# A change to a kernel

A Trainium2 kernel in Tile. Each change is traced through the code before it is run; then its result is given, and at the end why.

## The inputs

From the reference program:

~~~python
D_MODEL = 1024
BATCH = 1
SEQ = 1024
DEPTH = 2
N_META = 16
D_MIX = 1024
FOURIER_HEADS = 4
FOURIER_HEAD_DIM = 64
D_FOURIER = FOURIER_HEADS * FOURIER_HEAD_DIM
POOL_WINDOWS = (2, 4, 8, 16)
N_POOL_GROUPS = 4
POOL_GROUP_DIM = 64
D_POOL = N_POOL_GROUPS * POOL_GROUP_DIM
MLA_HEADS = 4
QK_NOPE_DIM = 128
QK_ROPE_DIM = 64
V_HEAD_DIM = 128
D_ATTN = MLA_HEADS * V_HEAD_DIM
Q_LORA_RANK = 384
KV_LORA_RANK = 256
ROPE_THETA = 10000.0
QUERY_BLOCK = 128
NORM_EPS = 1e-6
IN_SIZES = (D_FOURIER, D_FOURIER, D_POOL, D_POOL, Q_LORA_RANK, KV_LORA_RANK, QK_ROPE_DIM, D_ATTN)
D_IN = 2 * D_FOURIER + 2 * D_POOL + Q_LORA_RANK + KV_LORA_RANK + QK_ROPE_DIM + D_ATTN
kernel_name = "hymba_fnet_pool_mla_encoder"
_drawn_inputs = setup_inputs
def setup_inputs(seed: int = 0) -> dict:
    key = jax.random.key(seed)
    ks = jax.random.split(key, 13)
    f32 = jnp.float32
    nrm = lambda k, shape, fan: jax.random.normal(k, shape, f32) * (fan ** -0.5)
    return {
        "x": jax.random.normal(ks[0], (BATCH, SEQ, D_MODEL), f32),
        "meta_tokens": jax.random.normal(ks[1], (N_META, D_MODEL), f32),
        "norm_w": 1.0 + 0.02 * jax.random.normal(ks[2], (DEPTH, D_MODEL), f32),
        "w_in": nrm(ks[3], (DEPTH, D_MODEL, D_IN), D_MODEL),
        "fourier_w": nrm(ks[4], (DEPTH, FOURIER_HEADS, FOURIER_HEAD_DIM, FOURIER_HEAD_DIM), FOURIER_HEAD_DIM),
        "pool_w": nrm(ks[5], (DEPTH, N_POOL_GROUPS, POOL_GROUP_DIM, POOL_GROUP_DIM), POOL_GROUP_DIM),
        "pool_scale": 1.0 + 0.02 * jax.random.normal(ks[6], (DEPTH, D_POOL), f32),
        "q_norm_w": 1.0 + 0.02 * jax.random.normal(ks[7], (DEPTH, Q_LORA_RANK), f32),
        "w_uq": nrm(ks[8], (DEPTH, Q_LORA_RANK, MLA_HEADS * (QK_NOPE_DIM + QK_ROPE_DIM)), Q_LORA_RANK),
        "kv_norm_w": 1.0 + 0.02 * jax.random.normal(ks[9], (DEPTH, KV_LORA_RANK), f32),
        "w_ukv": nrm(ks[10], (DEPTH, KV_LORA_RANK, MLA_HEADS * (QK_NOPE_DIM + V_HEAD_DIM)), KV_LORA_RANK),
        "w_out": nrm(ks[11], (DEPTH, D_MIX, D_MODEL), D_MIX),
        "final_norm_w": 1.0 + 0.02 * jax.random.normal(ks[12], (D_MODEL,), f32),
    }
def setup_inputs(seed=0):
    import zlib
    import numpy as np
    out = dict(_drawn_inputs(seed))
    spreads = {}
    factors = {'norm_w': 4.224,
     'pool_scale': 7.785,
     'q_norm_w': 8.0,
     'kv_norm_w': 8.0,
     'final_norm_w': 2.888}
    for name, (base, spread) in spreads.items():
        noise = np.random.default_rng([zlib.crc32(name.encode()), seed]).standard_normal(out[name].shape)
        drawn = base * np.exp(spread * noise) if base else spread * noise
        out[name] = __import__('jax').numpy.asarray(drawn.astype(out[name].dtype))
    for name, factor in factors.items():
        out[name] = (out[name] * factor).astype(out[name].dtype)
    return out
~~~

## The kernel

This version passes the check below.

~~~python
import math
from contextlib import ExitStack
import concourse.bass as bass
import concourse.tile as tile
from concourse import mybir
from concourse.masks import make_identity
from concourse._compat import with_exitstack
F32 = mybir.dt.float32
F32R = mybir.dt.float32r
AF = mybir.ActivationFunctionType
ALU = mybir.AluOpType
AX = mybir.AxisListType
P = 128
L = 1040
META = 16
DEPTH = 2
D = 1024
KC = D // P
HEADS = 4
EPS = 1e-6
SCALE = 192.0 ** -0.5
NF = 262
COL = dict(f=0, fg=256, p=512, pg=768, cq=1024, ckv=1408, kr=1664, ag=1728)
FULL = [(0, 348), (348, 348), (696, 344)]
REAL = [(0, 512), (512, 512)]
V_NORM, V_PS, V_Q, V_KV, V_FIN = 0, 16, 20, 26, 30
NVEC = 38
def fp(ap):
    return ap.bitcast(F32)
@with_exitstack
def hymba_encoder(ctx: ExitStack, tc: tile.TileContext, ht, win, wkr, vecs, fw, pw, wuq, wuk, wuv,
                  wout, cos_t, sin_t, dft_t, feat_t, fix_t, out):
    nc = tc.nc
    ctr = [0]
    def nm(s):
        ctr[0] += 1
        return f"{s}_{ctr[0]}"
    const = ctx.enter_context(tc.tile_pool(name="const", bufs=1))
    sl_pool = ctx.enter_context(tc.tile_pool(name="slabs", bufs=NSLAB))
    w_pool = ctx.enter_context(tc.tile_pool(name="weights", bufs=8))
    k2_pool = ctx.enter_context(tc.tile_pool(name="mid", bufs=NMID))
    sm_pool = ctx.enter_context(tc.tile_pool(name="small", bufs=4))
    psum = ctx.enter_context(tc.tile_pool(name="psum", bufs=6, space=bass.MemoryType.PSUM))
    dram = ctx.enter_context(tc.tile_pool(name="scratch", bufs=1, space=bass.MemoryType.DRAM))
    def slab(name, dt=F32, shape=(P, 1056)):
        return sl_pool.tile(list(shape), dt, tag="slab", name=nm(name))
    def mid(name, shape, dt=F32R):
        return k2_pool.tile(list(shape), dt, tag="mid", name=nm(name))
    def small(name, shape, bufs=4):
        return sm_pool.tile(list(shape), F32, tag=name, name=nm(name), bufs=bufs)
    def bank(tag="mm"):
        return psum.tile([P, 512], F32, tag=tag, name=nm(tag), bufs=NMM if tag == "mm" else 8 - NMM)
    def mm(o, a, b, first, last):
        nc.tensor.matmul(o, a, b, start=first, stop=last)
    def mm3(o, wh, wl, xh, xl, first, last):
        mm(o, wh, xh, first, False)
        mm(o, wh, xl, False, False)
        mm(o, wl, xh, False, last)
    def hilo(hi, lo, src):
        nc.scalar.copy(hi, src)
        nc.vector.tensor_tensor(lo, src, fp(hi), ALU.subtract)
    ident = const.tile([P, P], F32, name="ident")
    make_identity(nc, ident)
    ones = const.tile([P, P], F32R, name="ones")
    nc.gpsimd.memset(fp(ones), 1.0)
    vec = const.tile([P, NVEC], F32, name="vec")
    fix = const.tile([P, 2, 16], F32, name="fix")
    def col(base, i):
        return vec[:, base + i:base + i + 1]
    jobs = []
    for l in range(DEPTH):
        for name in ("ckv", "kr", "p", "pg", "f", "fg", "ag", "cq"):
            if name == "kr":
                for hf in range(2):
                    jobs.append(("kr", wkr[l, :, 4 * hf:4 * hf + 4, :], 4, 64))
                continue
            halves = [(t, hf) for t in range({"ag": 4, "cq": 3}.get(name, 2)) for hf in range(2)]
            if l == 0 and name == "ckv":
                halves = [(0, 0), (1, 0), (0, 1), (1, 1)]
            for t, hf in halves:
                jobs.append(("w", win[l, TILE_OF[name] + t, :, 4 * hf:4 * hf + 4, :], 4, 128))
        for h in range(HEADS):
            jobs.append(("w", wuk[l, h], 2, 128))
        for o in range(KC):
            jobs.append(("w", wout[l, o, :, 0:4, :], 4, 128))
        for t in (4, 5):
            jobs.append(("w", wuq[l, t], 3, 128))
        for k in range(2):
            jobs.append(("w", wuv[l, k].unsqueeze(1), 1, 512))
        for t in range(4):
            jobs.append(("w", wuq[l, t], 3, 128))
        for o in range(KC):
            jobs.append(("pair", wout[l, o, :, 4:8, :], 4, 128))
    raw, split = {}, {}
    pos = [0, 0, 0]
    def w_load(upto):
        while pos[0] < min(upto, len(jobs)):
            kind, src, k, m = jobs[pos[0]]
            t = w_pool.tile([P, k, m], F32, tag="raw", name=nm("wraw"), bufs=3)
            nc.sync.dma_start(t, src)
            raw[pos[0]] = t
            pos[0] += 1
    def w_split(upto):
        while pos[1] < min(upto, len(jobs)):
            i = pos[1]
            kind, src, k, m = jobs[i]
            r = raw.pop(i)
            if kind == "kr":
                t = w_pool.tile([P, k, 2 * m], F32R, tag="whl", name=nm("whl"))
                hilo(t[:, :, 0:m], t[:, :, m:2 * m], r)
                split[i] = (t, None)
            elif kind == "pair":
                t = slab("wp", F32R, (P, 2, k, m))
                hilo(t[:, 0], t[:, 1], r)
                split[i] = (t[:, 0], t[:, 1])
            else:
                hi = w_pool.tile([P, k, m], F32R, tag="whl", name=nm("whi"))
                lo = w_pool.tile([P, k, m], F32R, tag="whl", name=nm("wlo"))
                hilo(hi, lo, r)
                split[i] = (hi, lo)
            pos[1] += 1
    def w_get():
        i = pos[2]
        ahead = i + 1
        while ahead < min(i + 3, len(jobs)) and jobs[ahead][0] != "pair":
            ahead += 1
        w_load(ahead)
        w_split(ahead)
        w_load(ahead + 2)
        pos[2] += 1
        return split.pop(i)
    def inv_rms(ssq, n, count, eps_row=None, alloc=None, mul=1.0):
        alloc = alloc or slab
        v, y, t = alloc("v"), alloc("y"), alloc("nt")
        if n > 512:
            sh, sl = alloc("sh", F32R), alloc("sl", F32R)
            hilo(sh[:, :n], sl[:, :n], ssq[:, :n])
        for c0, m in (FULL if n == L else REAL if n == L - META else [(0, n)]):
            b = bank("t")
            if n > 512:
                mm(b[:, :m], ones, sh[:, c0:c0 + m], True, False)
                mm(b[:, :m], ones, sl[:, c0:c0 + m], False, True)
            else:
                mm(b[:, :m], fp(ones), ssq[:, c0:c0 + m], True, True)
            if eps_row is None:
                nc.vector.tensor_scalar(v[:, c0:c0 + m], b[:, :m], 1.0 / count, EPS, ALU.mult, ALU.add)
            else:
                nc.vector.scalar_tensor_tensor(v[:, c0:c0 + m], b[:, :m], 1.0 / count, eps_row[:, c0:c0 + m],
                                               ALU.mult, ALU.add)
        nc.scalar.activation(y[:, :n], v[:, :n], AF.Abs_reciprocal_sqrt)
        nc.scalar.activation(t[:, :n], y[:, :n], AF.Square)
        nc.vector.scalar_tensor_tensor(t[:, :n], t[:, :n], -0.5 * mul, v[:, :n], ALU.mult, ALU.mult)
        nc.vector.scalar_tensor_tensor(y[:, :n], t[:, :n], 1.5 * mul, y[:, :n], ALU.add, ALU.mult)
        return v, y
    def add_square(acc, x, n):
        q = slab("sq")
        nc.scalar.activation(q[:, :n], x[:, :n], AF.Square)
        if acc is None:
            return q
        nc.vector.tensor_tensor(acc[:, :n], acc[:, :n], q[:, :n], ALU.add)
        return acc
    def norm_in(l, k, hh, hl, h):
        w = col(V_NORM, 8 * l + k)
        nc.scalar.activation(hh, h, AF.Copy, scale=w)
        nc.vector.scalar_tensor_tensor(hl, h, w, fp(hh), ALU.mult, ALU.subtract)
    h1_d = dram.tile([KC, P, L], F32, name="h1_d")
    part_d = [dram.tile([KC, P, L], F32, name=f"part_d{l}") for l in range(DEPTH)]
    gate_d = [dram.tile([HEADS, P, L], F32, name=f"gate_d{l}") for l in range(DEPTH)]
    HH, hs, ssq = [], [], None
    nc.sync.dma_start(vec, vecs)
    w_load(1)
    for k in range(KC):
        h = slab("h")
        for c0, n in (FULL if k == 0 else [(0, L)]):
            nc.sync.dma_start(h[:, c0:c0 + n], ht[k, :, c0:c0 + n])
            if k == 0 and c0 == 0:
                w_load(2)
        hs.append(h)
        if k == 3:
            w_load(3)
    for k in range(KC):
        hh, hl = slab("hh", F32R), slab("hl", F32R)
        for c0, n in (FULL if k == 0 else [(0, L)]):
            norm_in(0, k, hh[:, c0:c0 + n], hl[:, c0:c0 + n], hs[k][:, c0:c0 + n])
        HH.append((hh, hl))
        if k == 0:
            w_split(2)
    for h in hs:
        ssq = add_square(ssq, h, L)
    hs = []
    nc.sync.dma_start(fix, fix_t)
    for l in range(DEPTH):
        off = 0 if l == 0 else META
        NQ = L - off
        CQ = FULL if l == 0 else REAL
        h_src = ht if l == 0 else h1_d
        def in_tile(chunks, o0, evac):
            bs = [bank() for _ in chunks]
            for hf in range(2):
                hi, lo = w_get()
                for (c0, n), b in zip(chunks, bs):
                    for kk in range(4):
                        k = 4 * hf + kk
                        xh = HH[k][0][:, o0 + c0:o0 + c0 + n]
                        xl = HH[k][1][:, o0 + c0:o0 + c0 + n]
                        mm3(b[:, :n], hi[:, kk, :], lo[:, kk, :], xh, xl, k == 0, k == KC - 1)
                if hf == 0:
                    yield
            for (c0, n), b in zip(chunks, bs):
                evac(b[:, :n], c0, n)
        def run(gen):
            for _ in gen:
                pass
        def raw_tile(chunks, o0):
            z = slab("z")
            return z, in_tile(chunks, o0, lambda b, c0, n: nc.scalar.copy(z[:, c0:c0 + n], b))
        def scaled_tile(chunks, o0, shift=0, fn=None):
            z = slab("u")
            def evac(b, c0, n):
                o = z[:, shift + c0:shift + c0 + n]
                nc.vector.tensor_tensor(o, b, R[:, o0 + c0:o0 + c0 + n], ALU.mult)
                if fn is not None:
                    nc.scalar.activation(o, o, fn)
            return z, in_tile(chunks, o0, evac)
        def tile_now(pair):
            run(pair[1])
            return pair[0]
        zk = []
        if l == 0:
            zk = [slab("z"), slab("z")]
            bs = [[bank() for _ in FULL] for _ in range(2)]
            for hf in range(2):
                ws = [w_get(), w_get()]
                for kk in range(4):
                    k = 4 * hf + kk
                    for (hi, lo), bt in zip(ws, bs):
                        for (c0, n), b in zip(FULL, bt):
                            mm3(b[:, :n], hi[:, kk, :], lo[:, kk, :], HH[k][0][:, c0:c0 + n], HH[k][1][:, c0:c0 + n],
                                k == 0, k == KC - 1)
            for z, bt in zip(zk, bs):
                for (c0, n), b in zip(FULL, bt):
                    nc.scalar.copy(z[:, c0:c0 + n], b[:, :n])
            del ws, bs
            vh, R = inv_rms(ssq, L, D)
        else:
            zk.append(tile_now(raw_tile(FULL, 0)))
            vh, R = inv_rms(ssq, L, D)
            zk.append(tile_now(raw_tile(FULL, 0)))
        er = slab("er")
        nc.vector.tensor_scalar(er[:, :L], vh[:, :L], EPS, None, ALU.mult)
        s = add_square(add_square(None, zk[0], L), zk[1], L)
        del vh, ssq
        kz = slab("kz")
        ktmp = slab("ktmp")
        bs = [bank() for _ in FULL]
        for hf in range(2):
            t, _ = w_get()
            for ci, (c0, n) in enumerate(FULL):
                for kk in range(4):
                    k = 4 * hf + kk
                    b = bs[ci]
                    if k == 0:
                        mm(b[:, :n], t[:, kk, :], HH[k][0][:, c0:c0 + n], True, False)
                    mm(b[0:64, :n], t[:, kk, 0:64], HH[k][1][:, c0:c0 + n], False, False)
                    if k > 0:
                        mm(b[:, :n], t[:, kk, :], HH[k][0][:, c0:c0 + n], False, k == KC - 1)
        for (c0, n), b in zip(FULL, bs):
            nc.scalar.copy(ktmp[0:64, c0:c0 + n], b[64:128, :n])
            nc.vector.tensor_tensor(kz[0:64, c0:c0 + n], b[0:64, :n], ktmp[0:64, c0:c0 + n], ALU.add)
        nc.vector.tensor_tensor(kz[0:64, :L], kz[0:64, :L], R[0:64, :L], ALU.mult)
        ka, kb = slab("ka"), slab("kb")
        for i in range(4):
            nc.sync.dma_start(ka[32 * i:32 * i + 32, :L], kz[(i // 2) * 32:(i // 2) * 32 + 32, :L])
            nc.sync.dma_start(kb[32 * i:32 * i + 32, :L], kz[(1 - i // 2) * 32:(1 - i // 2) * 32 + 32, :L])
        cs, sn = slab("cos"), slab("sin")
        nc.sync.dma_start(cs[:, :L], cos_t)
        nc.sync.dma_start(sn[:, :L], sin_t)
        del kz, ktmp
        def normed(z, s, n, count, wbase, er_ap, mul=1.0):
            _, rr = inv_rms(s, n, count, er_ap, mul=mul)
            for i, zz in enumerate(z):
                nc.vector.scalar_tensor_tensor(zz[:, :n], zz[:, :n], col(wbase, i), rr[:, :n], ALU.mult, ALU.mult)
        def parts_of(z, n):
            res = []
            for zz in z:
                hi, lo = slab("ch", F32R), slab("cl", F32R)
                hilo(hi[:, :n], lo[:, :n], zz[:, :n])
                res.append((hi, lo))
            return res
        xp = []
        for j in range(2):
            x = tile_now(scaled_tile(FULL, 0, shift=8))
            nc.gpsimd.memset(x[:, 0:8], 0.0)
            nc.gpsimd.memset(x[:, 8 + L:16 + L], 0.0)
            xp.append(x)
            if j == 0:
                normed(zk, s, L, 256, V_KV + 2 * l, er[:, :L])
                del s
        nc.vector.tensor_tensor(ka[:, :L], ka[:, :L], cs[:, :L], ALU.mult)
        nc.vector.tensor_tensor(kb[:, :L], kb[:, :L], sn[:, :L], ALU.mult)
        nc.vector.tensor_tensor(ka[0:64, :L], ka[0:64, :L], kb[0:64, :L], ALU.subtract)
        nc.vector.tensor_tensor(ka[64:128, :L], ka[64:128, :L], kb[64:128, :L], ALU.add)
        del kb, cs, sn
        def windows(j):
            x = xp[j]
            lev = {}
            t = slab("t2")
            nc.vector.tensor_tensor(t[:, 0:1055], x[:, 0:1055], x[:, 1:1056], ALU.add)
            lev[2] = t
            w = 2
            top = 4 if j == 0 else 16
            n = 1055
            while w < top:
                rows = slice(64, 128) if 2 * w == top else slice(0, 128)
                t2 = slab("tw")
                n -= w
                nc.vector.tensor_tensor(t2[rows, 0:n], t[rows, 0:n], t[rows, w:w + n], ALU.add)
                w *= 2
                lev[w] = t2
                t = t2
            y = slab("yp")
            for half, w in enumerate((2, 4) if j == 0 else (8, 16)):
                r = slice(64 * half, 64 * half + 64)
                o = 8 - w // 2
                s_ = lev[w][r, o:o + L]
                for a, b in ((0, 0), (L - 8, 8)):
                    nc.vector.tensor_tensor(s_[:, a:a + 8], s_[:, a:a + 8], fix[r, j, b:b + 8], ALU.mult)
                nc.vector.scalar_tensor_tensor(y[r, :L], s_, 1.0 / w, x[r, 8:8 + L], ALU.mult, ALU.subtract)
            hi, lo = slab("yph", F32R), slab("ypl", F32R)
            hilo(hi[:, :L], lo[:, :L], y[:, :L])
            return hi, lo
        pwr = mid("pwr", [P, 2, P], F32)
        nc.sync.dma_start(pwr, pw[l].rearrange("j p c -> p j c"))
        pwh, pwl = mid("pwh", [P, 2, P]), mid("pwl", [P, 2, P])
        hilo(pwh, pwl, pwr)
        MIX = [None] * 4
        def split_mix(i, m):
            hi, lo = slab("mh", F32R), slab("ml", F32R)
            hilo(hi[:, :NQ], lo[:, :NQ], m[:, :NQ])
            MIX[i] = (hi, lo)
        def pool_mix(j):
            m = slab("pm")
            hi, lo = yp[j]
            for c0, n in CQ:
                b = bank()
                mm3(b[:, :n], pwh[:, j, :], pwl[:, j, :], hi[:, off + c0:off + c0 + n], lo[:, off + c0:off + c0 + n],
                    True, True)
                nc.vector.scalar_tensor_tensor(m[:, c0:c0 + n], b[:, :n], col(V_PS, 2 * l + j), PG[j][:, c0:c0 + n],
                                               ALU.mult, ALU.mult)
            split_mix(2 + j, m)
            yp[j] = PG[j] = None
        FH = []
        def fold(j):
            x = Fs[j]
            fe, fo = slab("fe"), slab("fo")
            nc.vector.tensor_tensor(fe[:, 1:521], x[:, 1:521], x[:, 1039:519:-1], ALU.add)
            nc.vector.tensor_tensor(fe[:, 0:1], x[:, 0:1], x[:, 0:1], ALU.add)
            nc.vector.tensor_tensor(fo[:, 1:521], x[:, 1:521], x[:, 1039:519:-1], ALU.subtract)
            nc.vector.memset(fo[:, 0:1], 0.0)
            a = slab("fa", shape=(P, 4, 264))
            for i, (src, op) in enumerate(((fe, ALU.add), (fe, ALU.subtract), (fo, ALU.subtract), (fo, ALU.add))):
                nc.vector.tensor_tensor(a[:, i, 0:261], src[:, 0:261], src[:, 520:259:-1], op)
            hi, lo = slab("fah", F32R, (P, 4, 264)), slab("fal", F32R, (P, 4, 264))
            hilo(hi[:, :, 0:261], lo[:, :, 0:261], a[:, :, 0:261])
            FH.append((hi, lo))
        yp, PG = [], []
        PG.append(tile_now(scaled_tile(CQ, off, fn=AF.Silu)))
        yp.append(windows(0))
        PG.append(tile_now(scaled_tile(CQ, off, fn=AF.Silu)))
        Fs = [tile_now(scaled_tile(FULL, 0))]
        yp.append(windows(1))
        del xp, x
        pool_mix(0)
        Fs.append(tile_now(scaled_tile(FULL, 0)))
        FG = [tile_now(scaled_tile(CQ, off, fn=AF.Silu))]
        pool_mix(1)
        del PG, yp
        fold(0)
        fold(1)
        del Fs
        fwr = mid("fwr", [P, 2, P], F32)
        nc.sync.dma_start(fwr, fw[l].rearrange("j p c -> p j c"))
        feat = mid("feat", [P, 2, P], F32)
        nc.sync.dma_start(feat, feat_t)
        mc = slab("mc", F32R, (P, 2, 4, P))
        b = bank("t")
        for part in range(2):
            for j in range(2):
                nc.tensor.matmul(b[:, (2 * part + j) * P:(2 * part + j + 1) * P], feat[:, part, :], fwr[:, j, :],
                                 start=True, stop=True)
        hilo(mc[:, 0], mc[:, 1], b.rearrange("p (a c) -> p a c", a=4))
        del fwr, feat
        FG.append(tile_now(scaled_tile(CQ, off, fn=AF.Silu)))
        Y = [slab("y0"), slab("y1")]
        def dft_z(ty):
            tabs, zs = [], []
            for c in range(3):
                t = mid("dt", [87, 2, NF])
                nc.gpsimd.dma_start(t, dft_t[ty, c])
                tabs.append(t)
            for c in range(3):
                b = bank("t")
                for j in range(2):
                    r = slice(87 * c, 87 * c + 87)
                    ah, al = FH[j][0][:, ty, r], FH[j][1][:, ty, r]
                    mi = 2 * (ty // 2) + j
                    mm3(b[0:87, j * P:(j + 1) * P], ah, al, mc[:, 0, mi, :], mc[:, 1, mi, :], True, True)
                z = mid("zt", [87, 2, 256])
                hilo(z[:, 0, :], z[:, 1, :], b[0:87, 0:256])
                zs.append(z)
            return tabs, zs
        def dft_y(ty, tz, cc):
            tabs, zs = tz
            odd = ty % 2
            for j in range(2):
                b = bank()
                for c in range(3):
                    zh, zl = zs[c][:, 0, j * P:(j + 1) * P], zs[c][:, 1, j * P:(j + 1) * P]
                    mm3(b[:, :NF], zh, zl, tabs[c][:, 0, :], tabs[c][:, 1, :], c == 0, c == 2)
                if ty < 2:
                    t = mid("sb", [P, NF], F32)
                    nc.scalar.copy(t, b[:, :NF])
                    cc.append(t)
                    continue
                y = Y[j]
                if odd:
                    nc.vector.tensor_tensor(y[:, 1:520:2], cc[j][:, 0:260], b[:, 0:260], ALU.subtract)
                    nc.vector.tensor_tensor(y[:, 1039:520:-2], cc[j][:, 0:260], b[:, 0:260], ALU.add)
                else:
                    nc.vector.tensor_tensor(y[:, 0:521:2], cc[j][:, 0:261], b[:, 0:261], ALU.subtract)
                    nc.vector.tensor_tensor(y[:, 1038:521:-2], cc[j][:, 1:260], b[:, 1:260], ALU.add)
        tz, cc = None, []
        seq = (0, 2, 1, 3)
        for t in range(HEADS):
            g, gen = scaled_tile(CQ, off, fn=AF.Silu)
            tz = dft_z(seq[t])
            next(gen)
            dft_y(seq[t], tz, cc)
            if seq[t] > 1:
                cc = []
            tz = None
            run(gen)
            nc.sync.dma_start(gate_d[l][t, :, :NQ], g[:, :NQ])
            del g, gen
        del FH, mc, R
        for j in range(2):
            nc.vector.tensor_tensor(FG[j][:, :NQ], FG[j][:, :NQ], Y[j][:, off:off + NQ], ALU.mult)
            split_mix(j, FG[j])
        del FG, Y
        zq, s = [], None
        for t in range(3):
            z = tile_now(raw_tile(CQ, off))
            s = add_square(s, z, NQ)
            zq.append(z)
            if t == 0:
                CK = parts_of(zk, L)
                del zk
            if t == 1:
                KRH, KRL = slab("krh", F32R), slab("krl", F32R)
                hilo(KRH[:, :L], KRL[:, :L], ka[:, :L])
                del ka
        del HH, z
        def nope(src, kc, chunks, name):
            hi, lo = slab(name + "h", F32R), slab(name + "l", F32R)
            wh, wl = w_get()
            for c0, n in chunks:
                b = bank()
                for k in range(kc):
                    mm3(b[:, :n], wh[:, k, :], wl[:, k, :], src[k][0][:, c0:c0 + n], src[k][1][:, c0:c0 + n],
                        k == 0, k == kc - 1)
                hilo(hi[:, c0:c0 + n], lo[:, c0:c0 + n], b[:, :n])
            return hi, lo
        KN = [nope(CK, 2, FULL, "kn") for _ in range(HEADS)]
        for o in range(KC):
            h = slab("hres")
            nc.sync.dma_start(h[:, :NQ], h_src[o, :, off:off + NQ])
            wh, wl = w_get()
            for c0, n in CQ:
                b = bank()
                for k in range(4):
                    mm3(b[:, :n], wh[:, k, :], wl[:, k, :], MIX[k][0][:, c0:c0 + n], MIX[k][1][:, c0:c0 + n],
                        k == 0, k == 3)
                nc.vector.tensor_tensor(h[:, c0:c0 + n], h[:, c0:c0 + n], b[:, :n], ALU.add)
            nc.sync.dma_start(part_d[l][o, :, :NQ], h[:, :NQ])
            del h
            if o == 0:
                normed(zq, s, NQ, 384, V_Q + 3 * l, er[:, off:off + NQ], SCALE)
                del s, er
            if o == 3:
                CQN = parts_of(zq, NQ)
                del zq
        del MIX
        cs, sn = slab("cos"), slab("sin")
        nc.sync.dma_start(cs[:, :NQ], cos_t[:, off:off + NQ])
        nc.sync.dma_start(sn[:, :NQ], sin_t[:, off:off + NQ])
        q1, q2 = slab("q1"), slab("q2")
        ta, tb = slab("ta"), slab("tb")
        w1, w2 = w_get(), w_get()
        for c0, n in CQ:
            r = slice(c0, c0 + n)
            b1, b2 = bank(), bank()
            for b, (wh, wl) in ((b1, w1), (b2, w2)):
                for k in range(3):
                    mm3(b[:, :n], wh[:, k, :], wl[:, k, :], CQN[k][0][:, r], CQN[k][1][:, r], k == 0, k == 2)
            nc.vector.tensor_tensor(q1[:, r], b1[:, :n], cs[:, r], ALU.mult)
            nc.vector.tensor_tensor(tb[:, r], b1[:, :n], sn[:, r], ALU.mult)
            nc.vector.tensor_tensor(ta[:, r], b2[:, :n], sn[:, r], ALU.mult)
            nc.vector.tensor_tensor(q2[:, r], b2[:, :n], cs[:, r], ALU.mult)
        nc.vector.tensor_tensor(q1[:, :NQ], q1[:, :NQ], ta[:, :NQ], ALU.subtract)
        nc.vector.tensor_tensor(q2[:, :NQ], q2[:, :NQ], tb[:, :NQ], ALU.add)
        del ta, tb, cs, sn
        parts = []
        for q in (q1, q2):
            hi, lo = slab("qrh", F32R), slab("qrl", F32R)
            hilo(hi[:, :NQ], lo[:, :NQ], q[:, :NQ])
            parts += [hi, lo]
        del q1, q2, q, hi, lo
        QR = []
        for h in range(HEADS):
            t = slab("qr", F32R)
            for i, src in enumerate(parts):
                nc.sync.dma_start(fp(t[32 * i:32 * i + 32, :NQ]), fp(src[32 * h:32 * h + 32, :NQ]))
            QR.append(t)
        del parts, src, t
        crh = const.tile([P, 2, 80], F32R, name=nm("crh"), tag="crh")
        crl = const.tile([P, 2, 80], F32R, name=nm("crl"), tag="crl")
        for i, t in enumerate((crh, crl)):
            nc.gpsimd.memset(fp(t), 0.0)
            for k in range(2):
                for r in (0, 32, 64):
                    nc.vector.tensor_copy(t[:, k, r:r + 16], fp(CK[k][i][:, 1024:1040]))
        wv = [w_get() for _ in range(2)]
        VV = []
        vr = const.tile([80, 512], F32R, name=nm("vr"), tag="vr")
        for c in range(9):
            b = bank()
            m = 80 if c == 8 else P
            for k in range(2):
                if c == 8:
                    xh, xl = crh[:, k, :], crl[:, k, :]
                else:
                    xh, xl = CK[k][0][:, c * P:(c + 1) * P], CK[k][1][:, c * P:(c + 1) * P]
                mm3(b[0:m, :], xh, xl, wv[k][0][:, 0, :], wv[k][1][:, 0, :], k == 0, k == 1)
            if c == 8:
                nc.scalar.copy(vr, b[0:80, :])
                nc.vector.tensor_tensor(vr[64:80, :], b[64:80, :], fp(vr[64:80, :]), ALU.subtract)
            else:
                v = slab("v", F32R, (P, 2, 512))
                hilo(v[:, 0, :], v[:, 1, :], b)
                VV.append(v)
        del CK, wv
        QN = [nope(CQN, 3, CQ, "qn") for _ in range(2)]
        groups = [(h, g, [256 * g, 256 * g + P]) for h in range(HEADS) for g in range(4)]
        def scores(h, c):
            qs = slice(c, c + P)
            (qh, ql), (kh, kl) = QN[h], KN[h]
            mx = small("mx", [P, 4])
            bs = []
            for i, (c0, n) in enumerate(FULL):
                ks = slice(c0, c0 + n)
                o = bank()[:, :n]
                mm(o, qh[:, qs], kh[:, ks], True, False)
                mm(o, qh[:, qs], kl[:, ks], False, False)
                mm(o, ql[:, qs], kh[:, ks], False, False)
                mm(o, QR[h][:, qs], KRH[:, ks], False, False)
                mm(o, QR[h][:, qs], KRL[:, ks], False, True)
                nc.vector.tensor_reduce(mx[:, i:i + 1], o, AX.X, ALU.max)
                bs.append(o)
            nc.vector.tensor_reduce(mx[:, 3:4], mx[:, 0:3], AX.X, ALU.max, negate=True)
            return P, mx, bs
        def scores_rest():
            q3h, q3l = mid("q3h", [P, 5, 64]), mid("q3l", [P, 4, 64])
            nc.gpsimd.memset(fp(q3h), 0.0)
            nc.gpsimd.memset(fp(q3l), 0.0)
            for h in range(HEADS):
                r = slice(16 * h, 16 * h + 16)
                nc.gpsimd.tensor_copy(q3h[:, h, r], fp(QN[h][0][:, 1024:1040]))
                nc.gpsimd.tensor_copy(q3l[:, h, r], fp(QN[h][1][:, 1024:1040]))
                nc.gpsimd.tensor_copy(q3h[:, 4, r], fp(QR[h][:, 1024:1040]))
            mx = small("mx", [P, 4])
            bs = []
            for i, (c0, n) in enumerate(FULL):
                ks = slice(c0, c0 + n)
                o = bank()[0:64, :n]
                for h in range(HEADS):
                    mm3(o, q3h[:, h, :], q3l[:, h, :], KN[h][0][:, ks], KN[h][1][:, ks], h == 0, False)
                mm(o, q3h[:, 4, :], KRH[:, ks], False, False)
                mm(o, q3h[:, 4, :], KRL[:, ks], False, True)
                nc.vector.tensor_reduce(mx[0:64, i:i + 1], o, AX.X, ALU.max)
                bs.append(o)
            nc.vector.tensor_reduce(mx[0:64, 3:4], mx[0:64, 0:3], AX.X, ALU.max, negate=True)
            return 64, mx, bs
        def transposes_rest(p):
            t3 = sm_pool.tile([P, 2, 8, 64], F32R, tag="t3", name=nm("t3"), bufs=1)
            r3 = sm_pool.tile([16, 2, 64], F32R, tag="r3", name=nm("r3"), bufs=1)
            b = bank("t")
            bv = b.rearrange("p (a c) -> p a c", a=8)
            for kc in range(8):
                nc.tensor.transpose(bv[:, kc, :], p[0:64, kc * P:(kc + 1) * P], ident[0:64, 0:64])
            hilo(t3[:, 0], t3[:, 1], bv)
            b = bank("t")
            nc.tensor.transpose(b[0:16, 0:64], p[0:64, 1024:1040], ident[0:64, 0:64])
            hilo(r3[:, 0, :], r3[:, 1, :], b[0:16, 0:64])
            return t3, r3
        def soft(sc, eng=None):
            m, mx, bs = sc
            p = slab("p")
            sums = small("sums", [P, 4])
            for i, (c0, n) in enumerate(FULL):
                nc.scalar.activation(p[0:m, c0:c0 + n], bs[i], AF.Exp, bias=mx[0:m, 3:4],
                                     accum_out=sums[0:m, i:i + 1])
            nc.vector.tensor_reduce(sums[0:m, 3:4], sums[0:m, 0:3], AX.X, ALU.add)
            nc.vector.reciprocal(sums[0:m, 3:4], sums[0:m, 3:4])
            if eng is nc.scalar:
                nc.scalar.activation(p[0:m, :L], p[0:m, :L], AF.Copy, scale=sums[0:m, 3:4])
            elif eng is None:
                nc.vector.tensor_scalar(p[0:m, :L], p[0:m, :L], sums[0:m, 3:4], None, ALU.mult)
            else:
                eng.tensor_tensor(p[0:m, :L], p[0:m, :L], sums[0:m, 3:4].broadcast_to([m, L]), ALU.mult)
            return p
        def transposes(grp, which):
            h, g, _, ps, pt = grp
            extra = l == 0 and g == 3
            hr = slice(16 * h, 16 * h + 16)
            for kp in which:
                b = bank("t")
                if kp == 4:
                    for t in range(2):
                        nc.tensor.transpose(b[0:16, t * P:(t + 1) * P], ps[t][:, 1024:1040], ident)
                    pr = sm_pool.tile([80, 272], F32R, tag="pr", name=nm("pr"), bufs=2)
                    nc.gpsimd.memset(fp(pr), 0.0)
                    nc.scalar.copy(pr[0:16, 0:256], b[0:16, 0:256])
                    nc.scalar.copy(pr[64:80, 0:256], b[0:16, 0:256])
                    nc.vector.tensor_tensor(pr[32:48, 0:256], b[0:16, 0:256], fp(pr[0:16, 0:256]), ALU.subtract)
                    if extra:
                        for r, i in ((0, 0), (32, 1), (64, 0)):
                            nc.gpsimd.tensor_copy(pr[r:r + 16, 256:272], fp(rest[1][:, i, hr]))
                    pt[4] = pr
                    continue
                hi, lo = mid("pth", [P, 2, 272]), mid("ptl", [P, 2, 272])
                bv = b.rearrange("p (a c) -> p a c", a=2)
                for a in range(2):
                    kc = 2 * kp + a
                    for t in range(2):
                        nc.tensor.transpose(bv[:, a, t * P:(t + 1) * P], ps[t][:, kc * P:(kc + 1) * P], ident)
                hilo(hi[:, :, 0:256], lo[:, :, 0:256], bv)
                if extra:
                    for i, t in enumerate((hi, lo)):
                        nc.gpsimd.tensor_copy(t[:, :, 256:272], fp(rest[0][:, i, 2 * kp:2 * kp + 2, hr]))
                pt[kp] = (hi, lo)
        gate, mixa, WP = {}, {}, []
        def values(grp):
            h, g, _, _, pt = grp
            c = 256 * g
            n = min(256 if l or g < 3 else 272, NQ - c)
            if h not in mixa:
                mixa[h] = (slab("mah", F32R), slab("mal", F32R))
            b = bank()
            vs = slice(h * P, h * P + P)
            for kc in range(8):
                ph, pl = pt[kc // 2][0][:, kc % 2, 0:n], pt[kc // 2][1][:, kc % 2, 0:n]
                mm(b[:, :n], VV[kc][:, 0, vs], ph, kc == 0, False)
                mm(b[:, :n], VV[kc][:, 0, vs], pl, False, False)
                mm(b[:, :n], VV[kc][:, 1, vs], ph, False, False)
            mm(b[:, :n], vr[:, vs], pt[4][:, :n], False, True)
            m = small("om", [P, 272], 2)
            nc.vector.tensor_tensor(m[:, :n], b[:, :n], gate[h][:, c:c + n], ALU.mult)
            hi, lo = mixa[h]
            hilo(hi[:, c:c + n], lo[:, c:c + n], m[:, :n])
        CO = [(0, 256), (256, 256), (512, 264), (776, 264)] if l == 0 else [(256 * i, 256) for i in range(4)]
        last = l + 1 == DEPTH
        HN, ssn = [], None
        def out_mm(ci, o):
            c0, n = CO[ci]
            b = bank()
            for k in range(4):
                mm3(b[:, :n], WP[o][0][:, k, :], WP[o][1][:, k, :], mixa[k][0][:, c0:c0 + n],
                    mixa[k][1][:, c0:c0 + n], k == 0, k == 3)
            return b
        def out_load(ci, q):
            c0, n = CO[ci]
            t = slab("hq", shape=(P, 4, 264))
            nc.sync.dma_start(t[:, :, :n], part_d[l][4 * q:4 * q + 4, :, c0:c0 + n].rearrange("o p n -> p o n"))
            return t
        def out_evac(ci, o, b, t):
            c0, n = CO[ci]
            cs_ = slice(c0, c0 + n)
            h = t[:, o % 4, :n]
            nc.vector.tensor_tensor(h, h, b[:, :n], ALU.add)
            if not last:
                norm_in(l + 1, o, HN[o][0][:, cs_], HN[o][1][:, cs_], h)
            if o == 0:
                nc.scalar.activation(ssn[:, cs_], h, AF.Square)
            else:
                q = mid("sq", [P, 272], F32)
                nc.scalar.activation(q[:, :n], h, AF.Square)
                eng = nc.vector if last and ci == 3 else nc.gpsimd
                eng.tensor_tensor(ssn[:, cs_], ssn[:, cs_], q[:, :n], ALU.add)
            if last:
                nc.scalar.activation(h, h, AF.Copy, scale=col(V_FIN, o))
            if not last and o % 4 == 3:
                nc.sync.dma_start(h1_d[o - 3:o + 1, :, cs_].rearrange("o p n -> p o n"), t[:, :, :n])
        def finish(ci, ts):
            c0, n = CO[ci]
            _, r = inv_rms(ssn[:, c0:c0 + n], n, D, alloc=lambda s_, dt=F32: mid(s_, [P, 272], dt))
            for o in range(KC):
                h = ts[o // 4][:, o % 4, :n]
                eng = nc.gpsimd if o % 4 == 3 else nc.vector
                eng.tensor_tensor(h, h, r[:, :n], ALU.mult)
                if o % 4 == 3:
                    nc.sync.dma_start(out[o - 3:o + 1, :, c0:c0 + n].rearrange("o p n -> p o n"), ts[o // 4][:, :, :n])
        prev, pend, rest = None, None, None
        for gi, (h, g, tiles) in enumerate(groups):
            if g == 0:
                gate[h] = slab("gate")
                nc.sync.dma_start(gate[h][:, :NQ], gate_d[l][h, :, :NQ])
            cur = (h, g, tiles, [], [None] * 5)
            sc = scores(h, tiles[0])
            if gi == 0:
                cur[3].append(soft(sc, nc.scalar))
                QN.append(nope(CQN, 3, CQ, "qn"))
            if pend is not None:
                values(pend)
                if pend[1] == 3:
                    gate.pop(pend[0])
            if gi > 0:
                cur[3].append(soft(sc, nc.scalar))
            if prev is not None:
                transposes(prev, (0, 1))
            sc = scores(h, tiles[1])
            if gi == 0:
                QN.append(nope(CQN, 3, CQ, "qn"))
                del CQN
            if prev is not None:
                transposes(prev, (2, 3, 4))
                prev[3].clear()
            cur[3].append(soft(sc))
            if l == 0 and gi == 1:
                rest = soft(scores_rest())
            if l == 0 and gi == 2:
                rest = transposes_rest(rest)
            if g == 3:
                QN[h] = KN[h] = QR[h] = None
            if gi >= 12:
                WP += [w_get(), w_get()]
            pend, prev = prev, cur
        del QN, KN, QR, KRH, KRL
        values(pend)
        tq = out_load(0, 0)
        early = [out_mm(0, o) for o in range(3)]
        transposes(prev, (0, 1, 2, 3, 4))
        prev[3].clear()
        early.append(out_mm(0, 3))
        values(prev)
        del VV, prev, cur, pend, rest
        gate.clear()
        if not last:
            HN += [(slab("hh", F32R), slab("hl", F32R)) for _ in range(KC)]
        ssn = slab("ssq")
        fin = None
        for ci in range(4):
            ts = []
            for o in range(KC):
                if o % 4 == 0:
                    t = tq if tq is not None else out_load(ci, o // 4)
                    tq = None
                    ts.append(t)
                b = early.pop(0) if early else out_mm(ci, o)
                out_evac(ci, o, b, t)
                if o == 2 and fin is not None:
                    finish(*fin)
                    fin = None
            if last:
                fin = (ci, ts)
            del t, ts
        if last:
            finish(*fin)
        else:
            HH, ssq = HN, ssn
        del mixa, WP, HN, ssn, fin
NSLAB = 36
NMID = 10
NMM = 6
TILE_OF = dict(f=0, fg=2, p=4, pg=6, cq=8, ckv=11, ag=13)
def _tables():
    import numpy as np
    def parts(x):
        hi = x.astype(np.float32)
        def r12(v):
            m, e = np.frexp(v)
            return np.ldexp(np.rint(m * 4096.0) / 4096.0, e)
        hi = r12(x)
        lo = r12(x - hi)
        return hi.astype(np.float32), lo.astype(np.float32)
    inv = np.float32(1.0) / (10000.0 ** (np.arange(0, 64, 2) / 64)).astype(np.float32)
    ang = (np.arange(L, dtype=np.float32)[:, None] * inv[None, :]).astype(np.float64)
    cos_t = np.tile(np.cos(ang).astype(np.float32).T, (4, 1))
    sin_t = np.tile(np.sin(ang).astype(np.float32).T, (4, 1))
    n = np.arange(261)
    dft = np.zeros((4, 261, 2, NF), np.float32)
    half = np.where((n == 0) | (n == 260), 0.5, 1.0)[:, None]
    for ty in range(4):
        odd = ty % 2
        k = 2 * np.arange(260 if odd else 261) + odd
        th = 2.0 * np.pi * ((n[:, None] * k[None, :]) % L) / L
        t = (np.cos(th) if ty < 2 else np.sin(th)) * half
        t[np.abs(t) < 1e-12] = 0.0
        dft[ty, :, 0, :len(k)], dft[ty, :, 1, :len(k)] = parts(t)
    dft = dft.reshape(4, 3, 87, 2, NF)
    c = np.arange(64)
    th = 2.0 * np.pi * ((c[:, None] * c[None, :]) % 64) / 64
    feat = np.zeros((P, 2, P), np.float32)
    nrm = 1.0 / math.sqrt(L * 64)
    for b in range(2):
        feat[64 * b:64 * b + 64, 0, 64 * b:64 * b + 64] = np.cos(th) * nrm
        feat[64 * b:64 * b + 64, 1, 64 * b:64 * b + 64] = np.sin(th) * nrm
    fix = np.ones((P, 2, 16), np.float32)
    for g, w in enumerate((2, 4, 8, 16)):
        r = slice(64 * (g % 2), 64 * (g % 2) + 64)
        for s in range(16):
            i = s if s < 8 else L - 16 + s
            cnt = min(i + w // 2, L) - max(i - w // 2, 0)
            fix[r, g // 2, s] = w / cnt
    return dict(cos_t=cos_t, sin_t=sin_t, dft_t=dft, feat_t=feat, fix_t=fix)
def layout(x, meta_tokens, norm_w, w_in, fourier_w, pool_w, pool_scale, q_norm_w, w_uq, kv_norm_w, w_ukv,
           w_out, final_norm_w):
    import numpy as np
    ht = np.concatenate([meta_tokens, x[0]], 0).T.reshape(KC, P, L)
    starts = {"f": 0, "fg": 256, "p": 512, "pg": 768, "cq": 1024, "ckv": 1408, "ag": 1728}
    cnt = {"cq": 3, "ag": 4}
    win = np.empty((DEPTH, 17, P, KC, P), np.float32)
    w4 = w_in.reshape(DEPTH, KC, P, -1)
    for name, c0 in starts.items():
        for t in range(cnt.get(name, 2)):
            win[:, TILE_OF[name] + t] = w4[..., c0 + P * t:c0 + P * t + P].transpose(0, 2, 1, 3)
    wkr = w4[..., 1664:1728].transpose(0, 2, 1, 3)
    def cols(v):
        return v.reshape(-1, P).T
    vecs = np.concatenate([cols(norm_w), cols(pool_scale), cols(q_norm_w), cols(kv_norm_w), cols(final_norm_w)], 1)
    fw = np.zeros((DEPTH, 2, P, P), np.float32)
    pw = np.zeros((DEPTH, 2, P, P), np.float32)
    for j in range(2):
        for b in range(2):
            s = slice(64 * b, 64 * b + 64)
            fw[:, j, s, s] = fourier_w[:, 2 * j + b]
            pw[:, j, s, s] = pool_w[:, 2 * j + b]
    uq = w_uq.reshape(DEPTH, 3, P, HEADS, 192)
    wuq = np.empty((DEPTH, 6, P, 3, P), np.float32)
    for h in range(HEADS):
        wuq[:, h] = uq[:, :, :, h, :128].transpose(0, 2, 1, 3)
    for i in range(2):
        wuq[:, 4 + i] = uq[..., 128 + 32 * i:160 + 32 * i].reshape(DEPTH, 3, P, P).transpose(0, 2, 1, 3)
    ukv = w_ukv.reshape(DEPTH, 2, P, HEADS, 256)
    wuk = ukv[..., :128].transpose(0, 3, 2, 1, 4)
    wuv = ukv[..., 128:].reshape(DEPTH, 2, P, 512)
    wout = w_out.reshape(DEPTH, KC, P, KC, P).transpose(0, 3, 2, 1, 4)
    return dict(ht=ht, win=win, wkr=wkr, vecs=vecs, fw=fw, pw=pw, wuq=wuq, wuk=wuk, wuv=wuv, wout=wout, **_tables())
_INS = ["ht", "win", "wkr", "vecs", "fw", "pw", "wuq", "wuk", "wuv", "wout", "cos_t", "sin_t", "dft_t", "feat_t",
        "fix_t"]
def kernel(**inputs):
    import numpy as np
    import concourse.bacc as bacc
    from concourse.bass_utils import run_bass_kernel_spmd
    lay = layout(**{k: np.asarray(v) for k, v in inputs.items()})
    nc = bacc.Bacc("TRN2", target_bir_lowering=False, num_devices=1)
    arrays, args = {}, []
    for name in _INS:
        a = np.ascontiguousarray(lay[name])
        arrays[f"in_{name}"] = a
        args.append(nc.dram_tensor(f"in_{name}", a.shape, mybir.dt.from_np(a.dtype), kind="ExternalInput").ap())
    args.append(nc.dram_tensor("out_0", (KC, P, L - META), F32, kind="ExternalOutput").ap())
    with tile.TileContext(nc, schedule_with_timeline_sim=True) as tc:
        hymba_encoder(tc, *args)
    r = run_bass_kernel_spmd(nc, [arrays], core_ids=[0])
    got = r.results[0]["out_0"]
    return np.ascontiguousarray(got.reshape(D, L - META).T)[None]
~~~

## The check

Each version is built for the chip and then run in the instruction-level simulator with its race detector on. The run must end, and the outputs must be finite and agree with the reference within bounds. A version can fail by a data race, a semaphore race, a deadlock, NaN or inf, wrong values, a read of memory that it has not written, or a refusal by the build. The simulator fills memory that was never written with NaN and refuses most reads of bytes that still belong to an earlier tile. Tile gives a tile its slot at its first write; tiles of one tag take their slots in the order in which the code first writes them, while other ready work may be reordered; a deadlock over slots is found when the kernel is built.

## Change 1, to the kernel above

~~~diff
--- before.py
+++ after.py
@@ -727,17 +727,17 @@
                 cur[3].append(soft(sc, nc.scalar))
             if prev is not None:
                 transposes(prev, (0, 1))
-            sc = scores(h, tiles[1])
-            if gi == 0:
+            if gi == 1:
                 QN.append(nope(CQN, 3, CQ, "qn"))
                 del CQN
+            sc = scores(h, tiles[1])
             if prev is not None:
                 transposes(prev, (2, 3, 4))
                 prev[3].clear()
             cur[3].append(soft(sc))
-            if l == 0 and gi == 1:
+            if l == 0 and gi == 2:
                 rest = soft(scores_rest())
-            if l == 0 and gi == 2:
+            if l == 0 and gi == 3:
                 rest = transposes_rest(rest)
             if g == 3:
                 QN[h] = KN[h] = QR[h] = None
~~~

### Trace

1. The diff, hunk by hunk.
 - The fourth `QN.append(nope(CQN, 3, CQ, "qn"))` with `del CQN` moves from gi 0, after the second `scores`, to gi 1, before the second `scores`. It touches tag "slab" (one hi/lo pair), "mm" banks, and one `w_get`.
 - `rest = soft(scores_rest())` moves from gi 1 to gi 2. It touches one slab, three mm banks and two mids.
 - `rest = transposes_rest(rest)` moves from gi 2 to gi 3. It touches "t" banks, t3 and r3.

2. Is `QN` complete when it is read? Groups 0 to 3 have h = 0, so `scores(0, ..)` reads `QN[0]`. `scores_rest` loops over `QN[0..3]` at gi 2, and the fourth entry is appended at gi 1. `QN[h] = KN[h] = QR[h] = None` first fires at gi 3, after that read. The names are sound.

3. Is `rest` a (t3, r3) pair when it is used? `extra = l == 0 and g == 3` first holds for group 3, which is `prev` at gi 4. At gi 3 `prev` is group 2, so extra is False. `transposes_rest` runs at gi 3, which closes the question.

4. Does the weight order hold? The jobs end with wuq 0..3 and then the pairs. The consumers remain two calls before the loop, one at gi 0, one at gi 1, and pairs from gi 12. The job for each call is the same.

5. Slab count, tag "slab", `NSLAB = 36`, layer 0, on entering the loop: `KN` 8, `KRH, KRL` 2, `QR` 4, `VV` 8 (c = 0..7; c = 8 goes to const `vr`), `CQN` 6, first two `QN` 4. The sum is 32. The gate makes 33. `CK`, `MIX`, `zq`, `er`, `parts` and `R` have had their last accesses.

6. gi 0, first trip: `soft(sc, nc.scalar)` writes p0, which makes 34. The third `nope` writes two more, which makes 36. All slots are taken. Then `scores(h, tiles[1])` fills three mm banks.

7. How did the old order get past 36? Next came the fourth `nope`: its 27 matmuls (3 chunks, 3 k, 3 products) need three mm banks, and `NMM = 6` gives three beside the held scores. No slab is written by those matmuls. Once they end, the six `CQN` slabs have no accessor left, and the `hilo` takes two of them. Then p1 takes another. The old order is tight but clear, and the count agrees with the passing code.

8. New order: after the third `nope`, the next slab first written is p1, from `cur[3].append(soft(sc))`. That is slab 37. Which of the 36 can leave first?
 - `VV` is read by `values`, first for group 0 at gi 2.
 - `KN`, `QR`, `KRH` and `KRL` are read by later scores. The three QN pairs are too, and the gate is read by `values`.
 - p0 is read by `transposes(prev, ..)` at gi 1. Each kp transposes `ps[0]` and `ps[1]` into one bank of tag "t", which has 8 - 6 = 2 bufs. At most two kp can start without p1, and none can be completed, so p0 keeps its slot.
 - `CQN` leaves only when the fourth `nope`'s matmuls are done.

9. Can those matmuls be issued ahead of p1? They need no slab, only mm banks and split weights. mm banks are first written in code order: scores tile 1 of gi 0 holds three, read by the `Exp` that writes p1. Then scores tile 0 of gi 1 takes the other three, read by the `Exp` that writes p2, and p2 comes behind p1 in the slab order. The fourth `nope`'s `bank()` would be the seventh live. It waits for a bank.

10. The cycle: p1 needs a slab; a slab needs `CQN` released; that needs the fourth `nope`'s matmuls; they need an mm bank; the banks free only when the exps for p1 and p2 run; both need slabs. Reordering ready work opens no link, since every remaining candidate is blocked on a slot.

11. Remaining places: at gi 2 `scores_rest` takes three mm banks after `soft(sc)` has drained its own, and two mids whose tag has 10 bufs. t3 and r3 have one buf each, used once. Nothing earlier than step 10 fails there.

12. Weighing: data order, names and weights hold. The slab and bank cycle stands on counts from printed lines (37 against 36, a seventh against 6) and does not depend on the schedule. The forecast is that the build finds a deadlock over slots in layer 0, first group.

Verdict before the run: it deadlocks (chance of passing: 4 in 100).

### Result

The version deadlocked.

~~~text
DeadlockException: Deadlock detected!
Tile pr_629_3795 (needed by I-3796, InstMemset from kernel.py::631) is waiting for a slot of tag 'pr' of pool 'small' (bufs=2); all of that tag's slots are held by pr_563_3447, pr_593_3585.
Tile wraw_898_5100 (needed by I-5101, InstDMACopy from kernel.py::100) is waiting for a slot of tag 'raw' of pool 'weights' (bufs=3); all of that tag's slots are held by wraw_505_3132, wraw_513_3176, wraw_896_5095.
Tile p_533_3308 (needed by I-3310, InstActivation from kernel.py::610) is waiting for a slot of tag 'slab' of pool 'slabs' (bufs=36); all of that tag's slots are held by ch_415_2670, ch_417_2674, ch_419_2678, cl_416_2671, cl_418_2675, cl_420_2679, gate_517_3214, knh_347_2300, knh_355_2335, knh_363_2370, knh_371_2405, knl_348_2301, knl_356_2336, knl_364_2371, knl_372_2406, krh_334_2202, krl_335_2203, p_522_3239, qnh_501_3126, qnh_509_3170, qnh_524_3247, qnl_502_3127, qnl_510_3171, qnl_525_3248, qr_471_2988, qr_472_2993, qr_473_2998, qr_474_3003, v_485_3044, v_487_3054, v_489_3064, v_491_3074, v [cut]
Tile mm_549_3367 (needed by I-3368, InstMatmult from kernel.py::54) is waiting for a slot of tag 'mm' of pool 'psum' (bufs=6); all of that tag's slots are held by mm_530_3286, mm_531_3293, mm_532_3300, mm_536_3317, mm_537_3324, mm_538_3331.
Tile t_556_3426 (needed by I-3429, InstMatmult from kernel.py::645) is waiting for a slot of tag 't' of pool 'psum' (bufs=2); all of that tag's slots are held by t_541_3347, t_544_3356.
If the tiles on a line above must be live at the same time, raise bufs= for their tag or give some of them another tag.
  line 872, in kernel: with tile.TileContext(nc, schedule_with_timeline_sim=True) as tc:
~~~

## Trying a fix

Step 10 found this fault. In the printed part of its cut line, `p_533_3308` waits on 36 slabs including the six `ch`/`cl` tiles, `p_522_3239` and `gate_517_3214`; `mm_549_3367` lacks a bank. One slab must be spared; `values` first reads the gate at gi 2.

~~~diff
--- before.py
+++ after.py
@@ -712,5 +712,5 @@
         prev, pend, rest = None, None, None
         for gi, (h, g, tiles) in enumerate(groups):
-            if g == 0:
+            if g == 2:
                 gate[h] = slab("gate")
                 nc.sync.dma_start(gate[h][:, :NQ], gate_d[l][h, :, :NQ])
~~~

Without the gate, p0, the third pair and p1 bring 32 slabs to 36, so p1's exps free banks for the deferred `nope`; p2 waits only for `transposes`. At gi 2, 30 slabs plus gate, `mixa`, p4, p5 and `rest` make 36. Each gate still loads before its first `values` and after the previous pop. The risk is the full mid tag at gi 2: eight `pth`/`ptl` plus `q3h` and `q3l` make exactly 10. Chance of passing: 88 in 100.

The patched version passed the check.

The pass confirms that one spare slab breaks the cycle with both parts of the change kept; the patched version was not run on a chip. "p2 waits only for `transposes`" is false: once p1's exps free banks, the fourth `nope`'s matmuls can also release the `CQN` slabs. The patch cures the fault. It gives up the early gate load, which is now issued in the trip whose `values(pend)` first reads that gate. Layer 1 shares the line.

## Why change 1 failed

The deciding rule is the stated Tile rule: a tile takes its slot at its first write, and tiles of one tag are first written in code order. In a full tag, the next first write therefore needs a release by work that does not itself wait for that write.

Before the change, the fourth `nope` stood ahead of `cur[3].append(soft(sc))` in gi 0. Its matmuls could take the three banks left beside the held scores, so the last readers of `CQN` finished before p1 had to be placed.

On a chip. The build stops while the instructions are being ordered, so no program exists and nothing reaches a chip.

The trace in hindsight. The forecast was right, by the real cause. Steps 8 to 10 decided it: p1 as the 37th slab, `CQN` the only possible release, and the fourth `nope` short of a seventh mm bank. The counts of steps 5 and 6 and the 27 matmuls of step 7 also hold. The result bears out the count of t banks in step 8: both are held and a third tile waits. The patched version keeps the new trips of `rest` and of the fourth `nope`, so it bears out steps 2, 3, 4 and 11 as well. No step rested on left-out lines.

To carry over. When the last reader of a group of tiles is moved later in a full slot tag, count the slots at the next first write, then check whether that reader can get every slot that it needs itself, here PSUM banks, without the blocked first write. Here the instructions that hold three of the banks are the exps that write the blocked tile. A tile that is loaded well before its first reader may be the slot to spare.
